# A change to a kernel

A Trainium2 kernel in Tile. Each change is traced through the code before it is run; then its result is given, and at the end why.

## The inputs

From the reference program:

~~~python
D_MODEL = 1024
BATCH = 1
SEQ = 512
DEPTH = 1
D_INNER = 2 * D_MODEL
SSD_HEAD_DIM = 64
SSD_HEADS = D_INNER // SSD_HEAD_DIM
SSD_GROUPS = 4
SSD_HEADS_PER_GROUP = SSD_HEADS // SSD_GROUPS
SSD_STATE = 128
CONV_WIDTH = 4
CHUNK = 128
XBC_WIDTH = D_INNER + 2 * SSD_GROUPS * SSD_STATE
DT_MIN = 0.001
DT_MAX = 0.1
POOL_WINDOWS = (2, 4, 8, 16)
POOL_GROUPS = len(POOL_WINDOWS)
POOL_WIDTH = D_MODEL
POOL_GROUP_WIDTH = POOL_WIDTH // POOL_GROUPS
N_BRANCHES = 2
D_FF = 4 * D_MODEL
N_MOD = 6
NORM_EPS = 1e-5
IN_SPLITS = (D_INNER,
             D_INNER + XBC_WIDTH,
             D_INNER + XBC_WIDTH + SSD_HEADS,
             D_INNER + XBC_WIDTH + SSD_HEADS + POOL_WIDTH)
IN_COLS = IN_SPLITS[-1] + N_BRANCHES * D_MODEL
ML_H = 4
ML_HD = D_MODEL // 8
ML_W = ML_H * ML_HD
ML_CONV = 4
ML_CHUNK = 64
ATT_H = 8
ATT_KV = 2
ATT_HD = 64
ATT_W = ATT_H * ATT_HD
WINDOW = 128
ATT_BLOCK = WINDOW
ROPE_THETA = 10000.0
MIX_W = ML_W + ATT_W
D_FF_2 = 2816
FFN_CONV = 3
def setup_inputs(seed=0):
    out = dict(first_inputs(seed))
    for name, value in second_inputs(seed + 1).items():
        if name != "x":
            out[name + "_2"] = value
    return out
def setup_inputs(seed=0):
    import zlib
    import numpy as np
    out = dict(_drawn_inputs(seed))
    spreads = {}
    factors = {'b_ada': 2.996,
     'conv_b': 8.0,
     'd_skip': 3.982,
     'ssd_norm_w': 3.702,
     'pre_mix_g_2': 4.133,
     'ml_conv_b_2': 64.0,
     'ml_i_b_2': 200.0,
     'ml_norm_g_2': 7.549,
     'attn_sinks_2': 4.611,
     'attn_norm_g_2': 4.135,
     'post_mix_g_2': 3.939,
     'pre_ffn_g_2': 2.952,
     'ffn_conv_b_2': 7.444,
     'post_ffn_g_2': 3.82}
    for name, (base, spread) in spreads.items():
        noise = np.random.default_rng([zlib.crc32(name.encode()), seed]).standard_normal(out[name].shape)
        drawn = base * np.exp(spread * noise) if base else spread * noise
        out[name] = __import__('jax').numpy.asarray(drawn.astype(out[name].dtype))
    for name, factor in factors.items():
        out[name] = (out[name] * factor).astype(out[name].dtype)
    return out
~~~

## The kernel

This version passes the check below. Parts that the changes do not touch are left out, as marked.

~~~python
from contextlib import ExitStack
import concourse.bass as bass
import concourse.tile as tile
from concourse import mybir
from concourse._compat import with_exitstack
F32 = mybir.dt.float32
F32R = mybir.dt.float32r
AF = mybir.ActivationFunctionType
ALU = mybir.AluOpType
AX = mybir.AxisListType
PSUM = bass.MemoryType.PSUM
P = 128
S = 512
D = 1024
NCH = 4
NEG = -1.0e30
C_ID, C_TRI, C_STR, C_LAST, C_NEG, C_ATT, C_CNT, C_COS, C_SIN = (
    0, 128, 256, 384, 512, 640, 896, 960, 1088)
C_W = 1216
@with_exitstack
def hybrid_kernel(
    ctx: ExitStack,
    tc: tile.TileContext,
    x, c, w_ada, b_ada, norm_mix_w, w_in, conv_w, conv_b, dt_bias, a_log, d_skip, ssd_norm_w,
    w_branch_ssd, pool_w, pool_scale, w_branch_pool, w_out, norm_mlp_w, w_up, w_down,
    norm_final_w, c_2, w_ada_2, b_ada_2, pre_mix_g_2, w_in_2, ml_conv_w_2, ml_conv_b_2,
    ml_i_b_2, ml_f_b_2, ml_norm_g_2, attn_sinks_2, attn_norm_g_2, w_out_2, post_mix_g_2,
    pre_ffn_g_2, w_up_2, ffn_conv_w_2, ffn_conv_b_2, w_down_2, post_ffn_g_2,
    consts,
    out,
):
    nc = tc.nc
    V, SC, G, PE = nc.vector, nc.scalar, nc.gpsimd, nc.tensor
    act = SC.activation
    dma = nc.sync.dma_start
    cp = ctx.enter_context(tc.tile_pool(name="cp", bufs=1))
    up = ctx.enter_context(tc.tile_pool(name="up", bufs=UB))
    wp = ctx.enter_context(tc.tile_pool(name="wp", bufs=WB))
    sp = ctx.enter_context(tc.tile_pool(name="sp", bufs=2))
    pp = ctx.enter_context(tc.tile_pool(name="pp", bufs=4, space=PSUM))
    def U(name, dt=F32):
        return up.tile([P, 512], dt, tag="u", name=name)
    def U129(name):
        return up.tile([P, 4, 129], F32, tag="u", name=name)
    def PS(name):
        return pp.tile([P, 512], F32, tag="ps", name=name)
    def PG(name):
        return pp.tile([P, 512], F32, tag="pg", name=name)
    def RAW(shape):
        return wp.tile(shape, F32, tag="raw", name="wraw", bufs=RB)
    def const(name, shape, dt=F32):
        return cp.tile(shape, dt, tag=name, name=name)
    def small(name, shape, dt=F32, bufs=2):
        return sp.tile(shape, dt, tag=name, name=name, bufs=bufs)
    def f(t):
        return t.bitcast(F32)
    def rows(a):
        if len(a.shape) == 1:
            return a.rearrange("(j p) -> j p", p=P)
        if len(a.shape) == 2:
            return a.rearrange("o (j p) -> (o j) p", p=P)
        return a.rearrange("o k (j p) -> (o k j) p", p=P)
    def stage(parts):
        raw = small("colraw", [P, P])
        o = 0
        for a in parts:
            dma(out=raw[o:o + a.shape[0]], in_=a)
            o += a.shape[0]
        return raw, o
    def columns(name, staged):
        raw, n = staged
        ps = PS("colps")
        PE.transpose(ps[:, 0:n], raw[0:n], ident[0:n, 0:n])
        t = const(name, [P, n])
        act(out=t, in_=ps[:, 0:n], func=AF.Copy)
        return t
    K = const("consts", [P, C_W])
    dma(out=K[:, 0:C_LAST], in_=consts[:, 0:C_LAST])
    stA = stage([rows(a) for a in (c, c_2, norm_mix_w, b_ada)])
    xa = x.rearrange("o (t p) (q n) -> p (o t) q n", p=P, n=512)
    X = []
    for t in range(NCH):
        row = []
        for q in range(2):
            u = U("x")
            dma(out=u, in_=xa[:, t, q])
            row.append(u)
        X.append(row)
    ident = K[:, C_ID:C_ID + P]
    tri = K[:, C_TRI:C_TRI + P]
    strict = K[:, C_STR:C_STR + P]
    last = K[:, C_LAST:C_LAST + P]
    ones = const("ones", [P, P])
    G.memset(ones, 1.0)
    mhalf = const("mhalf", [P, 16])
    G.memset(mhalf, -0.5)
    colA = columns("colA", stA)
    nm_col, ba_col = colA[:, 16:24], colA[:, 24:72]
    tc16 = small("tc16", [P, 16])
    act(out=tc16, in_=colA[:, 0:16], func=AF.Tanh, scale=0.5)
    csil = const("csil", [P, 16])
    V.scalar_tensor_tensor(out=csil, in0=tc16, scalar=1.0, in1=colA[:, 0:16], op0=ALU.add, op1=ALU.mult)
    V.tensor_scalar(out=csil, in0=csil, scalar1=0.5, scalar2=None, op0=ALU.mult)
    mod = [const("mod1", [P, 48]), const("mod2", [P, 48])]
    ada_w, bcol = [w_ada, w_ada_2], [ba_col, None]
    def ada_part(ci, srcs):
        n = len(srcs)
        kn = 8 // n
        acc = U("adacc2")[:, 0:n * P] if n > 1 else small("adacc", [P, P], bufs=ADB)
        for k0 in range(0, 8, kn):
            raw = RAW([P, kn, n * P])
            for i, col in enumerate(srcs):
                dma(out=raw[:, :, i * P:(i + 1) * P],
                    in_=ada_w[ci][0, k0 * P:(k0 + kn) * P, col * P:(col + 1) * P].rearrange("(k p) n -> p k n", p=P))
            for k in range(kn):
                s_ = csil[:, 8 * ci + k0 + k:8 * ci + k0 + k + 1]
                if k0 + k == 0:
                    V.tensor_scalar(out=acc, in0=raw[:, k], scalar1=s_, scalar2=None, op0=ALU.mult)
                else:
                    V.scalar_tensor_tensor(out=acc, in0=raw[:, k], scalar=s_, in1=acc, op0=ALU.mult, op1=ALU.add)
        def close():
            ps = PS("adaps")
            for i, col in enumerate(srcs):
                PE.matmul(ps[:, i:i + 1], lhsT=acc[:, i * P:(i + 1) * P], rhs=ones[:, 0:1], start=True, stop=True)
                V.tensor_tensor(out=mod[ci][:, col:col + 1], in0=ps[:, i:i + 1], in1=bcol[ci][:, col:col + 1], op=ALU.add)
        return close
    ada_todo = [(0, 16 + i) for i in range(8)] + [(0, 32 + i) for i in range(8)] + [(0, 24 + i) for i in range(8)] \
        + [(0, 40 + i) for i in range(8)] + [(1, i) for i in range(48)]
    pump_rate = [0, 0]
    ada_open = []
    def pump():
        pump_rate[1] += 1
        if ada_todo and pump_rate[0] and pump_rate[1] % pump_rate[0] == 0:
            ada_next()
    def ada_close(n):
        while len(ada_open) > n:
            ada_open.pop(0)()
    def ada_next(hold=False):
        if not hold:
            ada_close(1)
        elif len(ada_open) >= ADB - 2 or not ada_todo:
            return
        ci, col = ada_todo.pop(0)
        ada_open.append(ada_part(ci, [col]))
    def ada_until(ci, sec):
        while ada_todo and any(t == (ci, sec * 8 + i) for t in ada_todo for i in range(8)):
            ada_next()
        ada_close(0)
    def cols_to_rows(name, col):
        res = []
        for q in range(2):
            dg = U("dg")
            for j in range(4):
                V.tensor_scalar(out=dg[:, j * P:(j + 1) * P], in0=ident, scalar1=col[:, q * 4 + j:q * 4 + j + 1],
                                scalar2=None, op0=ALU.mult)
            ps = PS("rowps")
            PE.matmul(ps, lhsT=ones, rhs=dg, start=True, stop=True)
            t = U(name)
            act(out=t, in_=ps, func=AF.Copy)
            res.append(t)
        return res
    def gain_col(name, scale, w_col, n=8):
        t = const(name, [P, n])
        V.scalar_tensor_tensor(out=t, in0=scale, scalar=1.0, in1=w_col, op0=ALU.add, op1=ALU.mult)
        return t
    def hilo(raw, shape):
        hi = wp.tile(shape, F32R, tag="hi", name="whi")
        lo = wp.tile(shape, F32R, tag="lo", name="wlo")
        act(out=hi, in_=raw, func=AF.Copy)
        V.tensor_tensor(out=lo, in0=raw, in1=f(hi), op=ALU.subtract)
        return hi, lo
    def split_w(parts, kt=8):
        with tc.high_priority(offset=AHEAD):
            res = load_w(parts, kt)
        for _ in range(0, kt, 4):
            pump()
        return res
    def load_w(parts, kt):
        res = []
        for k0 in range(0, kt, 4):
            kn = min(4, kt - k0)
            raw = RAW([P, kn, 256])
            o = 0
            for a in parts:
                m = a.shape[-1]
                dma(out=raw[:, :, o:o + m], in_=a[k0 * P:(k0 + kn) * P].rearrange("(k p) n -> p k n", p=P))
                o += m
            hi, lo = hilo(raw[:, :, 0:o], [P, kn, o])
            res += [(hi[:, k], lo[:, k]) for k in range(kn)]
        return res
    def gemm_a(w, m, acts, n0=0, n1=S, ps=None):
        ps = ps or PG("ga")
        n = len(acts)
        i = 0
        for (wh, wl), (h, l) in zip(w, acts):
            for a, b in ((wh, h), (wh, l), (wl, h)):
                PE.matmul(ps[:, n0:n1], lhsT=a[:, m * P:(m + 1) * P], rhs=b[:, n0:n1], start=i == 0, stop=i == 3 * n - 1)
                i += 1
        return ps
# ... lines 200 to 202 left out
        held = []
        def mm(k, hi, lo, ts):
            h, l = acts[k]
            for t in ts:
                for j, (a, b) in enumerate(((h, hi), (h, lo), (l, hi))):
                    PE.matmul(pss[t][:, 0:ncols], lhsT=a[:, t * P:(t + 1) * P], rhs=b,
                              start=k == 0 and j == 0, stop=k == n - 1 and j == 2)
# ... lines 210 to 221 left out
    def gemm_full(wmat, acts, evac, tail=4, groups=((0, 1), (2, 3))):
        pss = [[PG("gb"), PS("gb")] for _ in range(NCH)]
        n = len(acts)
        tail = min(tail, n)
        held = []
        def mm(i, w, ts):
            for t in ts:
                h, l = (a[:, t * P:(t + 1) * P] for a in acts[i][1])
                for j, (a, b) in enumerate(((h, 0), (h, 1), (l, 0))):
                    for q in range(2):
                        PE.matmul(pss[t][q], lhsT=a, rhs=w[b][:, q * 512:(q + 1) * 512],
                                  start=i == 0 and j == 0, stop=i == n - 1 and j == 2)
        for i in range(n):
            k = acts[i][0]
            raw = RAW([P, 1024])
            dma(out=raw, in_=wmat[k * P:(k + 1) * P, :])
            w = hilo(raw, [P, 1024])
            if i % 2 and i < n - tail:
                ada_next(True)
            if i < n - tail:
                mm(i, w, range(NCH))
            else:
                mm(i, w, groups[0])
                held.append((i, w))
        evac(groups[0], pss)
        for ts in groups[1:]:
            for i, w in held:
                mm(i, w, ts)
            evac(ts, pss)
    def pair(name):
        return U(name + "h", F32R), U(name + "l", F32R)
    def split(src, p, scale=1.0):
        act(out=p[0], in_=src, func=AF.Copy)
        V.tensor_tensor(out=p[1], in0=src, in1=f(p[0]), op=ALU.subtract)
    def rsqrt(ss, n, eps, name):
        v = small(name + "v", [P, ss.shape[-1]])
        V.tensor_scalar(out=v, in0=ss, scalar1=1.0 / n, scalar2=eps, op0=ALU.mult, op1=ALU.add)
        r = small(name + "r", [P, ss.shape[-1]])
        G.tensor_tensor(out=r, in0=v, in1=mhalf[:, 0:ss.shape[-1]], op=ALU.pow)
        return r
    def row_ss(X, t):
        ss = small("nss", [P, 2], bufs=4)
        for q in range(2):
            j = U("njunk")
            act(out=j, in_=X[t][q], func=AF.Square, accum_out=ss[:, q:q + 1])
        s1 = small("ns1", [P, 1], bufs=4)
        V.tensor_tensor(out=s1, in0=ss[:, 0:1], in1=ss[:, 1:2], op=ALU.add)
        return s1
    def x_hat(X, t, r):
        row = []
        for q in range(2):
            u = U("nx")
            V.tensor_scalar(out=u, in0=X[t][q], scalar1=r, scalar2=None, op0=ALU.mult)
            row.append(u)
        return row
    def h_tile(xh, j, p, ts, gc, bc, on_act=False, bank=PS):
# ... lines 278 to 283 left out
        if on_act:
            act(out=tmp[:, 0:w], in_=ps[:, 0:w], func=AF.Identity, scale=gc, bias=bc)
            act(out=p[0][:, o], in_=tmp[:, 0:w], func=AF.Copy)
        else:
            act(out=p[0][:, o], in_=ps[:, 0:w], func=AF.Identity, scale=gc, bias=bc)
            V.tensor_scalar(out=tmp[:, 0:w], in0=ps[:, 0:w], scalar1=gc, scalar2=bc, op0=ALU.mult, op1=ALU.add)
        V.tensor_tensor(out=p[1][:, o], in0=tmp[:, 0:w], in1=f(p[0])[:, o], op=ALU.subtract)
    def norm_pair(X, H, ts, eps, gcol, bcol, bank=PS):
        xh = {}
        for t in ts:
            xh[t] = x_hat(X, t, rsqrt(row_ss(X, t), D, eps, "n"))
        for j in range(8):
            h_tile(xh, j, H[j], ts, gcol[:, j:j + 1], bcol[:, j:j + 1], bank=bank)
    def first_tiles(ws, acts):
        pss = [PG("ga") for _ in range(4)]
        for n0 in (0, 256):
            for i in range(4):
                gemm_a(ws[i // 2], i % 2, acts, n0, n0 + 256, pss[i])
        return pss
    def conv(ps, name, cols, taps, b):
        o = U(name)
        act(out=o, in_=ps, func=AF.Identity, scale=cols[taps - 1], bias=b)
        for d in range(1, taps):
            V.scalar_tensor_tensor(out=o[:, d:], in0=ps[:, 0:S - d], scalar=cols[taps - 1 - d],
                                   in1=o[:, d:], op0=ALU.mult, op1=ALU.add)
        return o
    def silu2(u):
        t = U("silt")
        act(out=t, in_=u, func=AF.Tanh)
        V.scalar_tensor_tensor(out=u, in0=t, scalar=1.0, in1=u, op0=ALU.add, op1=ALU.mult)
# ... lines 314 to 329 left out
    H = [pair("h") for _ in range(8)]
# ... lines 331 to 341 left out
        raw = RAW([P, 768])
# ... lines 343 to 347 left out
        hi, lo = hilo(raw, [P, 768])
# ... lines 349 to 365 left out
    def bcast_row(name, a):
        n = a.shape[-1]
        t = const(name, [P, n])
        dma(out=t, in_=a.rearrange("o n -> (o n)").partition_broadcast(P))
        return t
# ... lines 371 to 376 left out
    dma(out=gb_row[:, 4:8], in_=ml_f_b_2.rearrange("o n -> (o n)").partition_broadcast(P))
    nega = const("nega", [P, 32])
    act(out=nega, in_=alog_row, func=AF.Exp)
    V.tensor_scalar(out=nega, in0=nega, scalar1=-1.0, scalar2=None, op0=ALU.mult)
    dsk_col = const("dskc", [P, 16])
    V.tensor_copy(out=dsk_col[0:64], in_=dsk_row[0:64].rearrange("p (j r) -> p j r", r=2)[:, :, 0])
    V.tensor_copy(out=dsk_col[64:128], in_=dsk_row[64:128].rearrange("p (j r) -> p j r", r=2)[:, :, 1])
    ones_r = const("ones_r", [P, P], F32R)
    V.tensor_copy(out=ones_r, in_=ones)
    strict_r = const("strict_r", [P, P], F32R)
    V.tensor_copy(out=strict_r, in_=strict)
    ident_r = const("ident_r", [P, P], F32R)
    V.tensor_copy(out=ident_r, in_=ident)
    pend = []
    def later(fn):
        pend.append(fn)
    def settle(n=0):
        while len(pend) > n:
            pend.pop(0)()
    dtT = U("dtT")
    act(out=dtT[0:32], in_=fps[0][0:32], func=AF.Copy)
    def xbc_tile(ps, j, dst, key):
        src = U("xraw")
        act(out=src, in_=ps, func=AF.Copy)
        def finish():
            u = conv(src, "xs", [colB[:, k * 24 + j:k * 24 + j + 1] for k in range(4)], 4, colB[:, 96 + j:97 + j])
            silu2(u)
            dst[key] = u
        later(finish)
    XBC = {0: {}}
    xbc_tile(fps[1], 16, XBC[0], "B")
    xbc_tile(fps[2], 20, XBC[0], "C")
    for i in range(3):
        xbc_tile(fps[3 + i], i, XBC[0], i)
    w3 = wi[:, 2432:2560]
    def xbc_items(g):
        d = XBC.setdefault(g, {})
        st = {}
        def bc(m):
            if m == 0:
                st["w"] = split_w([wi[:, 4096 + g * P:4096 + (g + 1) * P], wi[:, 4608 + g * P:4608 + (g + 1) * P]])
            xbc_tile(gemm_a(st["w"], m, H), 16 + 4 * m + g, d, "BC"[m])
            settle(1)
        def xs_(i):
            if i % 2 == 0:
                st["w"] = split_w([wi[:, 2048 + g * 512 + i * P:2048 + g * 512 + (i + 2) * P]])
            xbc_tile(gemm_a(st["w"], i % 2, H), g * 4 + i, d, i)
            settle(1)
        return [lambda m=m: bc(m) for m in range(2)] + [lambda i=i: xs_(i) for i in range(4)]
    w = split_w([w3])
    xbc_tile(gemm_a(w, 0, H), 3, XBC[0], 3)
    settle(5)
    PT = [None] * 8
    def pool_in(ps, q, j):
        u = U("pu")
        act(out=u, in_=ps, func=AF.Copy)
        def finish():
            win = 2 << q
            s_ = u
            step = 1
            while step < win:
                n_ = U("pw")
                V.tensor_copy(out=n_[:, 0:step], in_=s_[:, 0:step])
                V.tensor_tensor(out=n_[:, step:], in0=s_[:, step:], in1=s_[:, 0:S - step], op=ALU.add)
                s_ = n_
                step *= 2
            V.tensor_tensor(out=s_[:, 0:16], in0=s_[:, 0:16], in1=K[:, C_CNT + q * 16:C_CNT + (q + 1) * 16], op=ALU.mult)
            V.scalar_tensor_tensor(out=s_[:, 16:], in0=s_[:, 16:], scalar=1.0 / win, in1=u[:, 16:],
                                   op0=ALU.mult, op1=ALU.subtract)
            V.tensor_tensor(out=s_[:, 0:16], in0=s_[:, 0:16], in1=u[:, 0:16], op=ALU.subtract)
            PT[j] = pair("p")
            split(s_, PT[j])
        later(finish)
    for q in (3, 2, 1, 0):
        w = split_w([wi[:, 5152 + q * 256:5152 + (q + 1) * 256]])
        for m in range(2):
            pool_in(gemm_a(w, m, H), q, 2 * q + m)
            settle(5)
    GP = []
    def pool_items(q):
        st = {}
        def gate(m):
            if m == 0:
                st["g"] = split_w([wi[:, 7200 + q * 256:7200 + (q + 1) * 256]])
                st["w"] = split_w([w_branch_pool[0, :, q * 256:(q + 1) * 256]])
            st[m] = U("gp")
            act(out=st[m], in_=gemm_a(st["g"], m, H), func=AF.Tanh, scale=0.5)
        def out_(m):
            t = st[m]
            V.scalar_tensor_tensor(out=t, in0=t, scalar=1.0, in1=gemm_a(st["w"], m, PW), op0=ALU.add, op1=ALU.mult)
            GP.append(t)
        return [it for m in range(2) for it in (lambda m=m: gate(m), lambda m=m: out_(m))]
    pool_early = pool_items(0) + pool_items(1)
    for i in (0, 2, 4, 6):
        pool_early[i]()
        settle(4 - i // 2)
    settle()
    ps = PS("dtps")
    for cc in range(NCH):
        PE.transpose(ps[:, cc * 32:(cc + 1) * 32], dtT[0:32, cc * P:(cc + 1) * P], ident[0:32, 0:32])
    y = U("dty")[:, 0:128]
    V.tensor_tensor(out=y.rearrange("p (c h) -> p c h", h=32), in0=ps[:, 0:128].rearrange("p (c h) -> p c h", h=32),
                    in1=dtb_row.unsqueeze(1).to_broadcast([P, 4, 32]), op=ALU.add)
    lp = log1p_exp_negabs(y, 128, "dt")
    dt = const("dt", [P, 128])
    V.scalar_tensor_tensor(out=dt, in0=y, scalar=0.0, in1=lp, op0=ALU.max, op1=ALU.add)
    a = const("a", [P, 128])
    V.tensor_tensor(out=a.rearrange("p (c h) -> p c h", h=32), in0=dt.rearrange("p (c h) -> p c h", h=32),
                    in1=nega.unsqueeze(1).to_broadcast([P, 4, 32]), op=ALU.mult)
    ahr = U("ahr", F32R)[:, 0:128]
    act(out=ahr, in_=a, func=AF.Copy)
    ah = const("ah", [P, 128])
    act(out=ah, in_=f(ahr), func=AF.Copy)
    al = const("al", [P, 128])
    V.tensor_tensor(out=al, in0=a, in1=ah, op=ALU.subtract)
    ps = PS("decps")
    PE.matmul(ps[:, 0:128], lhsT=strict, rhs=a, start=True, stop=True)
    PE.matmul(ps[:, 128:256], lhsT=ones, rhs=a, start=True, stop=True)
    dec = const("dec", [P, 256])
    act(out=dec, in_=ps[:, 0:256], func=AF.Exp)
    dS = const("dS", [P, 128])
    V.tensor_tensor(out=dS, in0=dec[:, 0:128], in1=dt, op=ALU.mult)
    cdec = dec[:, 128:256]
    PW = []
    for q in range(4):
        w = split_w([pool_w[0, q]], 2)
        for m in range(2):
            ps = gemm_a(w, m, PT[2 * q:2 * q + 2])
            sc = psc_col[:, 2 * q + m:2 * q + m + 1]
            p = pair("pw")
            act(out=p[0], in_=ps, func=AF.Copy, scale=sc)
            V.scalar_tensor_tensor(out=p[1], in0=ps, scalar=sc, in1=f(p[0]), op0=ALU.mult, op1=ALU.subtract)
            PW.append(p)
    for i in (1, 3, 5, 7):
        pool_early[i]()
    pump_rate[0] = 2
    hd = lambda t: t.rearrange("p (h d) -> p h d", d=64)
    YS = []
    def ssd_decay(g, cc, st):
        d = XBC[g]
        CA, xs = d["C"], [d[i] for i in range(4)]
        h0 = cc * 32 + g * 8
        cs = slice(cc * P, (cc + 1) * P)
        if cc == 0:
            BA = d["B"]
            ps = PS("btps")
            for k in range(NCH):
                PE.transpose(ps[:, k * P:(k + 1) * P], BA[:, k * P:(k + 1) * P], ident)
            st["BT"] = U("BT")
            act(out=st["BT"], in_=ps, func=AF.Copy)
            ps = PS("scps")
            for k in range(NCH):
                PE.matmul(ps[:, k * P:(k + 1) * P], lhsT=BA[:, k * P:(k + 1) * P], rhs=CA[:, k * P:(k + 1) * P],
                          start=True, stop=True)
            st["scm"] = U("scm")
            V.tensor_tensor(out=st["scm"].rearrange("p (c l) -> p c l", l=P), in0=ps.rearrange("p (c l) -> p c l", l=P),
                            in1=tri.unsqueeze(1).to_broadcast([P, 4, P]), op=ALU.mult)
            st["prev"] = None
            yield
        scm = st["scm"]
        ps = PS("xtps")
        for j in range(4):
            PE.transpose(ps[:, j * P:(j + 1) * P], xs[j][:, cs], ident)
        xdt = U("xdt")
        V.tensor_tensor(out=hd(xdt), in0=hd(ps), in1=dt[:, h0:h0 + 8].unsqueeze(2).to_broadcast([P, 8, 64]), op=ALU.mult)
        xdd = None
        if cc < 3:
            xdd = U("xdd")
            V.tensor_tensor(out=hd(xdd), in0=hd(ps), in1=dS[:, h0:h0 + 8].unsqueeze(2).to_broadcast([P, 8, 64]), op=ALU.mult)
        M, CE = [], []
        for q in range(2):
            yield
            mvh, mvl = U("mvh", F32R), U("mvl", F32R)
            for mv, src in ((mvh, ah), (mvl, al)):
                for i in range(4):
                    hh = h0 + q * 4 + i
                    act(out=mv[:, i * P:(i + 1) * P], in_=tri, func=AF.Copy, scale=src[:, hh:hh + 1])
            ps = PS("segps")
            PE.matmul(ps, lhsT=strict_r, rhs=mvh, start=True, stop=False)
            PE.matmul(ps, lhsT=strict_r, rhs=mvl, start=False, stop=True)
            E = U("E")
            act(out=E, in_=ps, func=AF.Exp)
            e3 = E.rearrange("p (h l) -> p h l", l=P)
            V.tensor_tensor(out=e3, in0=e3, in1=scm[:, cs].unsqueeze(1).to_broadcast([P, 4, P]), op=ALU.mult)
            M.append(E)
            if cc:
                ps = PS("acps")
                PE.matmul(ps, lhsT=ones_r, rhs=mvh, start=True, stop=False)
                PE.matmul(ps, lhsT=ones_r, rhs=mvl, start=False, stop=True)
                E = U("EC")
                act(out=E, in_=ps, func=AF.Exp)
                e3 = E.rearrange("p (h l) -> p h l", l=P)
                V.tensor_tensor(out=e3, in0=e3, in1=CA[:, cs].unsqueeze(1).to_broadcast([P, 4, P]), op=ALU.mult)
                CE.append(E)
        st[cc] = xdt, xdd, M, CE
        yield
    def ssd_out(g, cc, st):
        xs = [XBC[g][i] for i in range(4)]
        h0 = cc * 32 + g * 8
        cs = slice(cc * P, (cc + 1) * P)
        prev = st["prev"]
        xdt, xdd, M, CE = st.pop(cc)
        ps = PS("yps")
        for j in range(4):
            for r in range(2):
                hh = 2 * j + r
                PE.matmul(ps[r * 64:(r + 1) * 64, j * P:(j + 1) * P], lhsT=xdt[:, hh * 64:(hh + 1) * 64],
                          rhs=M[hh // 4][:, (hh % 4) * P:(hh % 4 + 1) * P], start=True, stop=cc == 0)
            if cc:
                for r in range(2):
                    hh = 2 * j + r
                    PE.matmul(ps[r * 64:(r + 1) * 64, j * P:(j + 1) * P], lhsT=prev[:, hh * 64:(hh + 1) * 64],
                              rhs=CE[hh // 4][:, (hh % 4) * P:(hh % 4 + 1) * P], start=False, stop=True)
        if cc < 3:
            ps2 = PS("stps")
            PE.matmul(ps2, lhsT=st["BT"][:, cs], rhs=xdd, start=True, stop=True)
            s_ = U("st")
            if cc == 0:
                act(out=s_, in_=ps2, func=AF.Copy)
            else:
                V.tensor_tensor(out=hd(s_), in0=hd(prev), in1=cdec[:, h0:h0 + 8].unsqueeze(2).to_broadcast([P, 8, 64]), op=ALU.mult)
                V.tensor_tensor(out=s_, in0=s_, in1=ps2, op=ALU.add)
# ... lines 599 to 612 left out
        V.tensor_tensor(out=sq[0], in0=sq[0], in1=sq[2], op=ALU.add)
        yield
        ps = PS("ssps")
        for cc in range(NCH):
            PE.matmul(ps[:, cc:cc + 1], lhsT=sq[0][:, cc * P:(cc + 1) * P], rhs=ones[:, 0:1], start=True, stop=True)
        r = rsqrt(ps[:, 0:4], P * len(tiles), eps, "g")
        dg = U("dg")
        for cc in range(NCH):
            V.tensor_scalar(out=dg[:, cc * P:(cc + 1) * P], in0=ident, scalar1=r[:, cc:cc + 1], scalar2=None, op0=ALU.mult)
        yield
        ps = PS("rbps")
        PE.matmul(ps, lhsT=ones, rhs=dg, start=True, stop=True)
        for j, t in enumerate(tiles):
            V.tensor_tensor(out=t, in0=t, in1=ps, op=ALU.mult)
            wc = wcol[:, j:j + 1]
            p = pair(name)
            act(out=p[0], in_=t, func=AF.Copy, scale=wc)
            V.scalar_tensor_tensor(out=p[1], in0=t, scalar=wc, in1=f(p[0]), op0=ALU.mult, op1=ALU.subtract)
            res.append(p)
        yield
    def z_items(g):
        st = {}
        def z(j):
            if j % 2 == 0:
                st["w"] = split_w([wi[:, g * 512 + j * P:g * 512 + (j + 2) * P]])
            ps = gemm_a(st["w"], j % 2, H)
            t = U("zt")
            act(out=t, in_=ps, func=AF.Tanh, scale=0.5)
            V.scalar_tensor_tensor(out=t, in0=t, scalar=1.0, in1=ps, op0=ALU.add, op1=ALU.mult)
            y_ = XBC[g][j]
            V.scalar_tensor_tensor(out=y_, in0=t, scalar=0.5, in1=y_, op0=ALU.mult, op1=ALU.mult)
        return [lambda j=j: z(j) for j in range(4)]
    def branch_items(g):
        st = {}
        def br(j):
            if j % 2 == 0:
                st["w"] = split_w([w_branch_ssd[0, g * 512:(g + 1) * 512, j * P:(j + 2) * P]], 4)
            ps = gemm_a(st["w"], j % 2, YT[g])
            if g == 0:
                u = U("ys")
                act(out=u, in_=ps, func=AF.Copy)
                YS.append(u)
            else:
                V.tensor_tensor(out=YS[j], in0=YS[j], in1=ps, op=ALU.add)
        return [lambda j=j: br(j) for j in range(8)]
    def gate_items(base, dst):
        st = {}
        def gate(j):
            if j % 2 == 0:
                st["w"] = split_w([wi[:, base + j * P:base + (j + 2) * P]])
            t = U("gate")
            act(out=t, in_=gemm_a(st["w"], j % 2, H), func=AF.Tanh, scale=0.5)
            dst.append(t)
        return [lambda j=j: gate(j) for j in range(8)]
    def norm_items(g):
        YT[g] = []
        return staged(rms_stages([XBC[g][j] for j in range(4)], 1e-5, ssdn_col[:, g * 4:g * 4 + 4], "y", YT[g]), 3)
    def weave(stages, items):
        total, done, items = sum(c_ for c_, _ in items), 0.0, list(items)
        for i, s_ in enumerate(stages):
            s_()
            while items and (i == len(stages) - 1 or done + 0.5 * items[0][0] <= total * (i + 1) / len(stages)):
                c_, it = items.pop(0)
                it()
                done += c_
    def costed(c_, items):
        return [(c_, it) for it in items]
    def take(items, share):
        total, done, res = sum(c_ for c_, _ in items), 0.0, []
        while items and done + 0.5 * items[0][0] <= total * share:
            done += items[0][0]
            res.append(items.pop(0))
        return res
    def staged(gen, n):
        return [lambda: next(gen) for _ in range(n)]
    YT, GS = {}, []
    sts = [{} for _ in range(4)]
    def decay_stages(k):
        g, cc = divmod(k, 4)
        if cc == 0:
            settle()
        return staged(ssd_decay(g, cc, sts[g]), 3 if cc else 4)
    for s_ in decay_stages(0):
        s_()
    late = pool_items(2) + pool_items(3)
    for g in range(4):
        fill = costed(5, xbc_items(g + 1) + late if g < 3 else gate_items(6176, GS))
        if g == 3:
            late, fill = [it for _, it in fill[4:]], fill[:4]
        else:
            late = []
        if g:
            n1, n2, n3 = costed(0, norm_items(g - 1))
            fill = costed(5, z_items(g - 1)) + [n1] + fill[:2] + [n2] + fill[2:4] + [n3] + fill[4:6] \
                + costed(2.5, branch_items(g - 1)) + fill[6:]
        for cc in range(NCH):
            k = g * 4 + cc
            stages = (decay_stages(k + 1) if k < 15 else []) + staged(ssd_out(g, cc, sts[g]), 2)
            weave(stages, take(fill, 1 / (4 - cc)))
        if g:
            del XBC[g - 1]
    ada_until(0, 2)
    GM = cols_to_rows("gm", mod[0][:, 16:24])
    MX = []
    def mix(q):
        V.scalar_tensor_tensor(out=GS[q], in0=GS[q], scalar=1.0, in1=YS[q], op0=ALU.add, op1=ALU.mult)
        V.tensor_tensor(out=GS[q], in0=GS[q], in1=GP[q], op=ALU.add)
        p = pair("mx")
        act(out=p[0], in_=GS[q], func=AF.Copy, scale=0.5)
        V.scalar_tensor_tensor(out=p[1], in0=GS[q], scalar=0.5, in1=f(p[0]), op0=ALU.mult, op1=ALU.subtract)
        MX.append(p)
    n1, n2, n3 = norm_items(3)
    for it in z_items(3) + [n1] + late[:2] + [n2] + late[2:3] + [n3] + late[3:]:
        it()
    for q, it in enumerate(branch_items(3)):
        it()
        mix(q)
    ada_until(0, 4)
    ada_until(0, 3)
    g_f = gain_col("gc_f", mod[0][:, 32:40], nf_col)
    sh_f = mod[0][:, 24:32]
    X = [[None, None] for _ in range(NCH)]
    for t in range(NCH):
        for q in range(2):
            X[t][q] = U("x")
            dma(out=X[t][q], in_=xa[:, t, q])
    H = [pair("h") for _ in range(8)]
    def evac_mix(ts, pss):
        for t in ts:
            for q in range(2):
                tmp = U("tmp")
                V.tensor_tensor(out=tmp, in0=pss[t][q], in1=GM[q], op=ALU.mult)
                V.tensor_tensor(out=X[t][q], in0=X[t][q], in1=tmp, op=ALU.add)
        norm_pair(X, H, ts, 1e-5, g_f, sh_f)
    gemm_full(w_out[0], list(enumerate(MX)), evac_mix)
    pump_rate[0] = 1
    X3, H2 = [[None, None] for _ in range(NCH)], []
    for half in range(2):
        HID = []
        def hidden(ps):
            r = U("relu")
            act(out=r, in_=ps, func=AF.Relu)
            V.tensor_tensor(out=r, in0=r, in1=r, op=ALU.mult)
            p = pair("hid")
            split(r, p)
            HID.append(p)
        for q in range(8):
            c0 = half * 2048 + q * 256
            w = split_w([w_up[0, :, c0:c0 + 256]])
            if half == 0 and q == 0:
                wf = w
                continue
            if half == 0 and q == 1:
                for ps in first_tiles([wf, w], H):
                    hidden(ps)
                continue
            for m in range(2):
                hidden(gemm_a(w, m, H))
        if half == 0:
            ada_until(0, 5)
            GF = cols_to_rows("gf", mod[0][:, 40:48])
        else:
            ada_until(1, 0)
            ada_until(1, 1)
            gc1 = gain_col("gc1", mod[1][:, 8:16], pm_col)
            sh1 = mod[1][:, 0:8]
            NF = []
            for q in range(2):
                u = U("nf")
# ... lines 782 to 798 left out
    H = H2
    w2 = w_in_2[0]
    GT = const("GT", [P, 32])
    Qr = [U("q") for _ in range(NCH)]
    KV = [U("kv") for _ in range(NCH)]
    def ev1(t, ps):
        V.tensor_tensor(out=GT[:, t * 8:(t + 1) * 8], in0=ps[:, 0:8], in1=gb_row, op=ALU.add)
        act(out=Qr[t][:, 0:504], in_=ps[:, 8:512], func=AF.Copy)
    def ev2(t, ps):
        V.tensor_copy(out=Qr[t][:, 504:512], in_=ps[:, 0:8])
        act(out=KV[t][:, 0:256], in_=ps[:, 8:264], func=AF.Copy)
    gemm_b(w2, H, 2048, 512, ev1, ((0, 1), (2, 3)))
    gemm_b(w2, H, 2560, 264, ev2)
    gf = small("gf", [P, 16], bufs=1)
    gi = small("gi", [P, 16], bufs=1)
    gt3 = GT.rearrange("p (c e) -> p c e", e=8)
    V.tensor_copy(out=gi.rearrange("p (c h) -> p c h", h=4), in_=gt3[:, :, 0:4])
# ... lines 816 to 827 left out
    LS, FT, MT = U("LS"), U("FT"), U("MT")
# ... lines 829 to 837 left out
    V.tensor_copy(out=mtok, in_=ps[:, 0:16])
    mnt = small("mnt", [P, 16], bufs=1)
    V.tensor_scalar(out=mnt, in0=mtok, scalar1=-1.0, scalar2=None, op0=ALU.mult)
    expm = const("expm", [P, 16])
# ... lines 842 to 846 left out
    PE.matmul(ps[:, 48:64], lhsT=last, rhs=mtok, start=True, stop=True)
    mnew = small("mnew", [P, 20], bufs=1)
    V.memset(mnew[:, 0:4], 0.0)
    V.tensor_copy(out=mnew[:, 4:20], in_=ps[:, 48:64])
    ew = small("ew", [P, 48], bufs=1)
    V.tensor_tensor(out=ew[:, 0:16], in0=ps[:, 0:16], in1=mnew[:, 0:16], op=ALU.add)
    V.tensor_tensor(out=ew[:, 0:16], in0=ew[:, 0:16], in1=mtok, op=ALU.subtract)
# ... lines 854 to 859 left out
    KS = 128.0 ** -0.5
# ... lines 861 to 866 left out
    QK = []
    VX = [U129("vx") for t in range(NCH)]
    OG = [U("og") for _ in range(NCH)]
    def qk_pair(q):
        w = split_w([w2[:, q * 256:(q + 1) * 256]])
        for m in range(2):
            j = q * 2 + m
            cols = [colC[:, k * 8 + j:k * 8 + j + 1] for k in range(4)]
            u = conv(gemm_a(w, m, H), "qk", cols, 4, colC[:, 32 + j:33 + j])
            silu2(u)
            QK.append(u)
    def evv(t, ps):
        act(out=VX[t][:, :, 0:128], in_=ps.rearrange("p (h d) -> p h d", d=P), func=AF.Copy)
        V.memset(VX[t][:, :, 128:129], 1.0)
    def evo(t, ps):
        act(out=OG[t], in_=ps, func=AF.Tanh, scale=0.5)
        V.tensor_scalar(out=OG[t], in0=OG[t], scalar1=0.5, scalar2=0.5, op0=ALU.mult, op1=ALU.add)
    QT = [U("qT") for _ in range(4)]
    KT = [U("kT") for _ in range(2)]
    OA = [U("oa") for _ in range(4)]
# ... lines 887 to 889 left out
        def rope(src, n, dst1, dst2):
            rc, rs = U("rc"), U("rs")
            s3 = src.rearrange("p (h d) -> p h d", d=32)
            c3 = rc[:, 0:n * 64].rearrange("p (h d) -> p h d", d=32)
            q3 = rs[:, 0:n * 64].rearrange("p (h d) -> p h d", d=32)
            V.tensor_tensor(out=c3, in0=s3, in1=cos.unsqueeze(1).to_broadcast([P, 2 * n, 32]), op=ALU.mult)
            V.tensor_tensor(out=q3, in0=s3, in1=sin.unsqueeze(1).to_broadcast([P, 2 * n, 32]), op=ALU.mult)
            c4 = rc[:, 0:n * 64].rearrange("p (h e d) -> p h e d", e=2, d=32)
            q4 = rs[:, 0:n * 64].rearrange("p (h e d) -> p h e d", e=2, d=32)
            for o1, o2 in zip(dst1, dst2):
                V.tensor_tensor(out=o1, in0=c4[:, :, 0], in1=q4[:, :, 1], op=ALU.subtract)
                V.tensor_tensor(out=o2, in0=c4[:, :, 1], in1=q4[:, :, 0], op=ALU.add)
# ... lines 902 to 916 left out
    def att_stages(b):
        k0 = (b - 1) * P if b else 0
        nk = 2 * P if b else P
        mo = C_ATT if b else C_ATT + P
        mx = small("amx", [P, 8])
        sm = {}
        for hq in range(2):
# ... lines 924 to 937 left out
            yield
        nm = small("anm", [P, 8])
        V.scalar_tensor_tensor(out=nm, in0=mx, scalar=0.125, in1=sink_row, op0=ALU.mult, op1=ALU.max)
        es = small("aes", [P, 8])
        V.tensor_tensor(out=es, in0=sink_row, in1=nm, op=ALU.subtract)
        V.tensor_scalar(out=nm, in0=nm, scalar1=-1.0, scalar2=None, op0=ALU.mult)
        act(out=es, in_=es, func=AF.Exp)
        den = small("aden", [P, 8])
        for h in range(8):
            u = sm[h]
# ... lines 948 to 977 left out
    HM = [U("hm") for _ in range(NCH)]
    blk = ident[0:4, 0:4].unsqueeze(2).to_broadcast([4, 4, P])
    mst = {"C": None}
    def ml_stages(cc):
        Cst = mst["C"]
        cs = slice(cc * P, (cc + 1) * P)
        MV = U("MV")
# ... lines 985 to 999 left out
        E = U("mE")
# ... lines 1001 to 1006 left out
        if cc < 3:
# ... lines 1008 to 1015 left out
            for i in range(2):
# ... lines 1017 to 1021 left out
                if cc == 0:
                    act(out=Cn[:, i * 2:i * 2 + 2], in_=p3, func=AF.Copy)
                else:
                    for r_ in range(2):
                        h = i * 2 + r_
# ... lines 1027 to 1049 left out
        yield
        dn = small("mdn", [P, 4])
        for i in range(2):
            V.scalar_tensor_tensor(out=dn[:, i * 2:i * 2 + 2], in0=tot[i][:, :, 128], scalar=-1.0,
                                   in1=tot[i][:, :, 128], op0=ALU.mult, op1=ALU.max)
        V.tensor_tensor(out=dn, in0=dn, in1=expm[:, cc * 4:cc * 4 + 4], op=ALU.max)
        V.reciprocal(out=dn, in_=dn)
        ss = small("mss", [P, 4])
        for h in range(4):
            j_ = U("mjunk")
# ... lines 1060 to 1069 left out
    def evac_att(q):
        def ev(t, ps):
            part[t][q] = U("wpart")
            act(out=part[t][q], in_=ps, func=AF.Copy)
        return ev
# ... lines 1075 to 1090 left out
    def post(src, t, GG, before=None):
        if before is not None:
            for q in range(2):
                V.tensor_tensor(out=before[t][q], in0=src[t][q], in1=before[t][q], op=ALU.add)
            src = before
        r = rsqrt(row_ss(src, t), D, 1e-6, "n")
        for q in range(2):
            y = U("py")
            V.scalar_tensor_tensor(out=y, in0=src[t][q], scalar=r, in1=GG[q], op0=ALU.mult, op1=ALU.mult)
            V.tensor_tensor(out=X[t][q], in0=X[t][q], in1=y, op=ALU.add)
    A = [staged(att_stages(b), 5) for b in range(4)]
    M = [staged(ml_stages(cc), 4) for cc in range(4)]
    def run(*stages):
        for s_ in stages:
            s_()
    AT = []
# ... lines 1107 to 1119 left out
    gemm_b(w2, H, 1024, 512, evv)
    run(A[3][0], A[3][1], A[2][3], A[2][4], A[3][2])
    run(M[0][0])
    gemm_b(w2, H, 1536, 512, evo)
    run(A[3][3], A[3][4], M[0][1], M[1][0], n_att[0], M[0][2], M[1][1], n_att[1], M[0][3], M[2][0], n_att[2])
    gemm_b(wo2[512:1024], AT, 0, 512, evac_att(0))
    run(M[1][2], M[2][1], M[1][3], M[3][0], M[2][2])
    ml_rows(0)
    gemm_b(wo2[512:1024], AT, 512, 512, evac_att(1))
    run(M[3][1], M[2][3], M[3][2])
    ada_until(1, 2)
    ada_until(1, 4)
    ada_until(1, 3)
    sc2 = mod[1][:, 32:40]
    gc2 = gain_col("gc2", sc2, pf_col)
    sh2 = mod[1][:, 24:32]
    g1_col = const("g1_col", [P, 8])
    V.tensor_tensor(out=g1_col, in0=mod[1][:, 16:24], in1=pmix_col, op=ALU.mult)
    G1 = cols_to_rows("g1", g1_col)
    run(M[3][3])
    ml_rows(1)
    H = [pair("h") for _ in range(8)]
    wo = []
    for k in range(4):
        raw = RAW([P, 1024])
        dma(out=raw, in_=wo2[k * P:(k + 1) * P, :])
        wo.append(hilo(raw, [P, 1024]))
    for ts, bank in (((0, 1), PG), ((2, 3), PS)):
        pss = {t: [bank("go"), bank("go")] for t in ts}
        for k in range(4):
            for t in ts:
                h, l = (a_[:, t * P:(t + 1) * P] for a_ in MT2[k])
                for j, (a_, b_) in enumerate(((h, 0), (h, 1), (l, 0))):
                    for q in range(2):
                        PE.matmul(pss[t][q], lhsT=a_, rhs=wo[k][b_][:, q * 512:(q + 1) * 512],
                                  start=k == 0 and j == 0, stop=k == 3 and j == 2)
        for t in ts:
            post(pss, t, G1, part)
        norm_pair(X, H, ts, 1e-6, gc2, sh2, bank)
    pump_rate[0] = 2
    def ffn_cols(j):
        return [colD[:, j:j + 1], colD[:, 44 + j:45 + j], colE[:, j:j + 1]], colE[:, 44 + j:45 + j]
    acts = []
    def hidden2(i, psg, psv):
        cols, b = ffn_cols(i)
        gg = conv(psg, "gg", cols, 3, b)
        act(out=gg, in_=gg, func=AF.Gelu_apprx_tanh)
        cols, b = ffn_cols(22 + i)
        vv = conv(psv, "vv", cols, 3, b)
        V.tensor_tensor(out=gg, in0=gg, in1=vv, op=ALU.mult)
        p = pair("f")
        split(gg, p)
        acts.append((i, p))
    part = [[None, None] for _ in range(NCH)]
    def evac_part(ts, pss):
        for t in ts:
            for q in range(2):
                part[t][q] = U("py")
                act(out=part[t][q], in_=pss[t][q], func=AF.Copy)
    for i in range(22):
        if i == 11:
            gemm_full(w_down_2[0], acts, evac_part)
            acts = []
        w = split_w([w_up_2[0, :, i * P:(i + 1) * P], w_up_2[0, :, 2816 + i * P:2816 + (i + 1) * P]])
        if i == 0:
            wf = w
        elif i == 1:
            pss = first_tiles([wf, w], H)
            hidden2(0, pss[0], pss[1])
            hidden2(1, pss[2], pss[3])
        else:
            hidden2(i, gemm_a(w, 0, H), gemm_a(w, 1, H))
    ada_until(1, 5)
    g2_col = const("g2_col", [P, 8])
    V.tensor_tensor(out=g2_col, in0=mod[1][:, 40:48], in1=pffn_col, op=ALU.mult)
    G2 = cols_to_rows("g2", g2_col)
    def evac_out(ts, pss):
        for t in ts:
            post(pss, t, G2, part)
            for q in range(2):
                dma(out=out[0, t * P:(t + 1) * P, q * 512:(q + 1) * 512], in_=X[t][q])
    gemm_full(w_down_2[0], acts, evac_out, groups=((0, 1), (2,), (3,)))
AHEAD = 0
UB = 64
ADB = 10
WB = 5
RB = 4
_INS = ['x', 'c', 'w_ada', 'b_ada', 'norm_mix_w', 'w_in', 'conv_w', 'conv_b', 'dt_bias', 'a_log', 'd_skip',
        'ssd_norm_w', 'w_branch_ssd', 'pool_w', 'pool_scale', 'w_branch_pool', 'w_out', 'norm_mlp_w', 'w_up',
        'w_down', 'norm_final_w', 'c_2', 'w_ada_2', 'b_ada_2', 'pre_mix_g_2', 'w_in_2', 'ml_conv_w_2',
        'ml_conv_b_2', 'ml_i_b_2', 'ml_f_b_2', 'ml_norm_g_2', 'attn_sinks_2', 'attn_norm_g_2', 'w_out_2',
        'post_mix_g_2', 'pre_ffn_g_2', 'w_up_2', 'ffn_conv_w_2', 'ffn_conv_b_2', 'w_down_2', 'post_ffn_g_2']
def shape_constants():
    import numpy as np
    k = np.zeros((P, C_W), np.float32)
    r = np.arange(P)
    k[:, C_ID:C_ID + P] = np.eye(P)
    k[:, C_TRI:C_TRI + P] = r[:, None] <= r[None, :]
    k[:, C_STR:C_STR + P] = r[:, None] > r[None, :]
    k[P - 1, C_LAST:C_LAST + P] = 1.0
    k[:, C_NEG:C_NEG + P] = np.where(r[None, :] < r[:, None], NEG, 0.0)
    k[:, C_ATT:C_ATT + P] = np.where(r[None, :] > r[:, None], 0.0, NEG)
    k[:, C_ATT + P:C_ATT + 2 * P] = np.where(r[None, :] <= r[:, None], 0.0, NEG)
    for q in range(4):
        k[:, C_CNT + q * 16:C_CNT + (q + 1) * 16] = 1.0 / np.minimum(np.arange(1, 17), 2 << q)
    inv = np.float32(10000.0) ** (-np.arange(32, dtype=np.float32) / np.float32(32))
    ang = np.arange(S, dtype=np.float32)[:, None] * inv[None, :].astype(np.float32)
    k[:, C_COS:C_COS + P] = np.cos(ang).reshape(4, P, 32).transpose(1, 0, 2).reshape(P, P)
    k[:, C_SIN:C_SIN + P] = np.sin(ang).reshape(4, P, 32).transpose(1, 0, 2).reshape(P, P)
    return k
def kernel(**inputs):
    import numpy as _np
    import concourse.bacc as _bacc
    import concourse.tile as _tile
    from concourse import mybir as _mybir
    from concourse.bass_utils import run_bass_kernel_spmd as _run
    nc = _bacc.Bacc("TRN2", target_bir_lowering=False, num_devices=1)
    arrays, args = {}, []
    given = [(n, _np.ascontiguousarray(inputs[n])) for n in _INS] + [("consts", shape_constants())]
    for name, arr in given:
        arrays[f"in_{name}_dram"] = arr
        args.append(nc.dram_tensor(f"in_{name}_dram", arr.shape, _mybir.dt.from_np(arr.dtype), kind="ExternalInput").ap())
    out = nc.dram_tensor("out_0_dram", (1, S, D), F32, kind="ExternalOutput").ap()
    with _tile.TileContext(nc) as tc:
        hybrid_kernel(tc, *args, out)
    res = _run(nc, [arrays], core_ids=[0])
    return res.results[0]["out_0_dram"]
~~~

## The check

Each version is built for the chip and then run in the instruction-level simulator with its race detector on. The run must end, and the outputs must be finite and agree with the reference within bounds. A version can fail by a data race, a semaphore race, a deadlock, NaN or inf, wrong values, a read of memory that it has not written, or a refusal by the build. The simulator fills memory that was never written with NaN and refuses most reads of bytes that still belong to an earlier tile. Tile gives a tile its slot at its first write; tiles of one tag take their slots in the order in which the code first writes them, while other ready work may be reordered; a deadlock over slots is found when the kernel is built. The race detector takes semaphore waits and drains, with what follows from them, as order. Queue order serves between TensorE's matmuls and transposes, except in the row-tile case below; on another engine it does not order a compute instruction's write after an earlier compute instruction's read, whatever the distance. It also counts as data races, when nothing orders them, two engines on one PSUM bank and 32-partition quadrant, reads included; two matmuls from different row tiles of one tiling mode into one bank and quadrant; and two Pool instructions in which different Q7 cores both read or both write the same 16 partitions, the cores being counted from each operand's start partition. A wait on an engine's compute instruction covers its earlier compute instructions. Most reads of SBUF or PSUM bytes last written under another tensor's name are refused, padding included.

## Change 1, to the kernel above

~~~diff
--- before.py
+++ after.py
@@ -106,7 +106,7 @@
     def ada_part(ci, srcs):
         n = len(srcs)
         kn = 8 // n
-        acc = U("adacc2")[:, 0:n * P] if n > 1 else small("adacc", [P, P], bufs=ADB)
+        acc = small("adacc2", [P, 2 * P]) if n > 1 else small("adacc", [P, P], bufs=ADB)
         for k0 in range(0, 8, kn):
             raw = RAW([P, kn, n * P])
             for i, col in enumerate(srcs):
@@ -466,10 +466,11 @@
             V.scalar_tensor_tensor(out=t, in0=t, scalar=1.0, in1=gemm_a(st["w"], m, PW), op0=ALU.add, op1=ALU.mult)
             GP.append(t)
         return [it for m in range(2) for it in (lambda m=m: gate(m), lambda m=m: out_(m))]
-    pool_early = pool_items(0) + pool_items(1)
-    for i in (0, 2, 4, 6):
-        pool_early[i]()
-        settle(4 - i // 2)
+    outs = [pool_items(q) for q in range(4)]
+    for q in range(4):
+        for m in range(2):
+            outs[q][2 * m]()
+            settle(4 - q)
     settle()
     ps = PS("dtps")
     for cc in range(NCH):
@@ -507,8 +508,8 @@
             act(out=p[0], in_=ps, func=AF.Copy, scale=sc)
             V.scalar_tensor_tensor(out=p[1], in0=ps, scalar=sc, in1=f(p[0]), op0=ALU.mult, op1=ALU.subtract)
             PW.append(p)
-    for i in (1, 3, 5, 7):
-        pool_early[i]()
+    for it in (outs[0][1], outs[0][3], outs[1][1], outs[1][3]):
+        it()
     pump_rate[0] = 2
     hd = lambda t: t.rearrange("p (h d) -> p h d", d=64)
     YS = []
@@ -694,7 +695,7 @@
         return staged(ssd_decay(g, cc, sts[g]), 3 if cc else 4)
     for s_ in decay_stages(0):
         s_()
-    late = pool_items(2) + pool_items(3)
+    late = [outs[2][1], outs[2][3], outs[3][1], outs[3][3]]
     for g in range(4):
         fill = costed(5, xbc_items(g + 1) + late if g < 3 else gate_items(6176, GS))
         if g == 3:
@@ -1201,7 +1202,7 @@
     gemm_full(w_down_2[0], acts, evac_out, groups=((0, 1), (2,), (3,)))
 AHEAD = 0
 UB = 64
-ADB = 10
+ADB = 6
 WB = 5
 RB = 4
 _INS = ['x', 'c', 'w_ada', 'b_ada', 'norm_mix_w', 'w_in', 'conv_w', 'conv_b', 'dt_bias', 'a_log', 'd_skip',
~~~

### Trace

1. The diff, hunk by hunk.
 - `ada_part`: for `n > 1`, `acc` moves from pool `up`, tag "u" (64 slots), to pool `sp`, tag "adacc2", `[P, 2 * P]`, default `bufs=2`.
 - Early pool gates: `outs` holds four item lists, one per q. All eight `gate` items now run before the dt section, with `settle(4 - q)` after each. The `gate` of m = 0 loads `st["g"]` and `st["w"]` through `split_w`, which touches tags "raw" (RB = 4), "hi" and "lo" (WB = 5).
 - After the PW loop: the four `out_` items of q = 0, 1 run, as before.
 - `late`: now the four `out_` items of q = 2, 3, without gates.
 - `ADB`: 10 becomes 6, which sets the "adacc" slots and the limit in `ada_next(hold=True)`.

2. Hunk 1. Is `[P, 2 * P]` the right width? The printed caller `ada_next` passes `[col]`, so n = 1 and the "adacc" branch is taken there. The callers with several sources lie in left-out lines (`ada_todo` starts at section 2, so sections 0 and 1 are opened there). For n = 2, `acc` is `[P, 256]` and the slices `acc[:, i * P:(i + 1) * P]` fit. Whether n can be 4, and how many `close` calls stay open against two slots, is not printed. First write of `acc` is the `V.tensor_scalar` at `k0 + k == 0`, and the later `scalar_tensor_tensor` reads follow it. Nothing is decided here.

3. Space. "adacc" drops from 10 × 512 B to 6 × 512 B, which is 2048 B less per partition. "adacc2" adds 2 × 1024 B, which is 2048 B more. The net is zero, so a space refusal does not follow.

4. `ADB = 6`. With `hold=True`, `ada_next` returns when `len(ada_open) >= 4`, so at most four accumulators are open. Without hold, `ada_close(1)` leaves one before a new one opens. Peak open is four, below six slots. `ada_close` emits the closing matmul before the next reuse. This closes within the printed lines.

5. `settle` in the new loop. `gate` appends nothing to `pend`. The pool input loop ends with `settle(5)`, so at most five finishers remain; the limits 4, 4, 3, 3, 2, 2, 1, 1 and then the plain `settle()` drain them. PT[j] is therefore written before the PW loop. GP order is q = 0, 0, 1, 1 and then 2, 2, 3, 3 from `late`, so `GP[q]` in `mix` still matches. Values are not disturbed by the index changes.

6. Question: do the "hi" and "lo" slots suffice for four loaded but unused `st["w"]`? `load_w` with kt = 8 makes `k0` = 0 and 4, so each `split_w` takes two "hi" and two "lo" tiles. The pool is `wp` with `bufs=WB`, and `hilo` passes no `bufs`, so each tag has five slots. `w_branch_pool[0, :, q*256:(q+1)*256]` is loaded with the default kt = 8, so each q keeps two "hi" and two "lo" until both its `out_` items have run their matmuls.

7. First trip, q = 0. Number the "hi" slots 1 to 5. `st["g"]` takes 1 and 2; `st["w"]` takes 3 and 4. The gate matmuls for m = 0 and m = 1 read only g and H, after which 1 and 2 come free. Held: 3 and 4 by w0.

8. Second trip, q = 1. Free are 1, 2, 5. `st["g"]` takes two, say 5 and 1. The first w1 tile takes 2. The second w1 tile must wait for a g1 tile. The gates of q = 1 need only g1 and H, not w1, so they can proceed as other ready work; the g1 tiles are released and the second w1 tile takes 5. Held: 3, 4 (w0) and 2, 5 (w1). One slot, 1, is free. This agrees with the passing code: there the next "hi" writes are the `split_w([pool_w[0, q]], 2)` tiles, kt = 2, one tile each, which pass through that single slot one after the other, so that WB = 5 is just enough.

9. Middle trip, q = 2, new in this place. `st["g"]` needs two "hi" tiles. The first, k = 0 to 3, takes slot 1. The second, k = 4 to 7, needs another slot. Who could release one?
 - Slot 1 itself: its tile is read by `gemm_a(st["g"], m, H)` for m = 0 and m = 1. The matmuls on the second g2 tile are not needed to read the first one, so perhaps slot 1 can be released once both m have done their first-half matmuls.
 That possibility has to be followed, since the two gates use separate PSUM tiles (`PG`, four "pg" slots). `gemm_a` emits all 24 matmuls of m = 0 before those of m = 1. If TensorE work of m = 1 were pulled ahead of the waiting second half of m = 0, slot 1 would come free and the second g2 tile could be placed.

10. That escape does not save the version. Even granting it for g2, the next "hi" tiles in written order are the two of w2. With w0 and w1 on four slots, the first w2 tile would take the fifth once g2 is done. The second w2 tile then finds all five slots held by w0, w0, w1, w1 and w2.

11. What releases those five? Each is last read by `gemm_a(st["w"], m, PW)` in `out_`. The earliest `out_` calls are `outs[0][1]` and `outs[0][3]`, which read `PW`. The `PW` pairs are made by `gemm_a(w, m, PT[2 * q:2 * q + 2])` with `w = split_w([pool_w[0, q]], 2)`. Those `pool_w` splits need a "hi" and a "lo" slot of the same tags, and their first writes come after those of g2, w2, g3 and w3. Tiles of one tag are first written in code order, so they cannot overtake the second w2 tile.

12. The cycle is closed: the second w2 tile (or already the second g2 tile) waits for a w0 or w1 release; that waits for `out_` of q = 0 or 1; that waits for PW; PW waits for a `pool_w` "hi" tile; and this stands behind the waiting tile in its tag. `lo` repeats the same count. No reordering of ready work breaks it, as every holder waits on PW. `AHEAD = 0` in `high_priority` changes no order of first writes.

13. Last trip, q = 3: it would need two more held "hi" for w3, so eight held w tiles in all against five slots. It is not reached.

14. Remaining places. The four extra `gp` tiles take "u" slots earlier; their total cannot be formed with lines left out. PE operands and dtypes of the moved calls are unchanged. The left-out callers of `ada_part` stay undecided.

15. Weighing. The slot cycle on "hi"/"lo" is certain on every schedule, and it is found while the kernel is built, before any value is computed. The unseen `ada_part` callers are only a possibility. The forecast is a deadlock over slots found at build.

Verdict before the run: it deadlocks (chance of passing: 2 in 100).

### Result

The version deadlocked.

~~~text
DeadlockException: Deadlock detected!
Tile whi_1337 (needed by I-1339, InstActivation from kernel.py::169) is waiting for a slot of tag 'hi' of pool 'wp' (bufs=5); all of that tag's slots are held by whi_1146, whi_1152, whi_1240, whi_1246, whi_1331.
Tile wraw_1426 (needed by I-1427, InstDMACopy from kernel.py::186) is waiting for a slot of tag 'raw' of pool 'wp' (bufs=4); all of that tag's slots are held by wraw_1335, wraw_1408, wraw_1414, wraw_1420.
If the tiles on a line above must be live at the same time, raise bufs= for their tag or give some of them another tag.
  line 1244, in kernel: with _tile.TileContext(nc) as tc:
~~~

## Trying a fix

Steps 10 to 12 found it. `whi_1337` is the second w2 tile; `whi_1146`, `whi_1152` (w0), `whi_1240`, `whi_1246` (w1) and `whi_1331` (first w2) hold the 5 "hi" slots. The `wraw_1426` line follows from it. Each branch weight must be loaded at its first `out_`.

~~~diff
--- before.py
+++ after.py
@@ -459,8 +459,9 @@
             if m == 0:
                 st["g"] = split_w([wi[:, 7200 + q * 256:7200 + (q + 1) * 256]])
-                st["w"] = split_w([w_branch_pool[0, :, q * 256:(q + 1) * 256]])
             st[m] = U("gp")
             act(out=st[m], in_=gemm_a(st["g"], m, H), func=AF.Tanh, scale=0.5)
         def out_(m):
+            if m == 0:
+                st["w"] = split_w([w_branch_pool[0, :, q * 256:(q + 1) * 256]])
             t = st[m]
             V.scalar_tensor_tensor(out=t, in0=t, scalar=1.0, in1=gemm_a(st["w"], m, PW), op0=ALU.add, op1=ALU.mult)
~~~

No branch weight is now held while PW is made: gate weights free their slots after two gates, and `pool_w` tiles follow. Each `out_` pair holds two of five slots. All eight gates stay early. The risk is the "u" tag: eight gp tiles beside H, PW and two decays come to about 65 of 64 in code order, but the late `out_` calls write no new "u" tile, so they can run ahead and release PW. Chance of passing: 77 in 100.

The patched version passed the check.

The run confirms that the slot cycle is gone, and the patch cures it; the patched version was not run on a chip. All eight gates stay early, but the w loads of q = 0 and 1 no longer precede the `PW` loop, as they did in the passing kernel. The try's "Each branch weight must be loaded at its first `out_`" is therefore too strict: that kernel holds the weights of q = 0 and 1 across the `PW` loop and passes, and it is the branch weights of q = 2 and 3 that exceed the five slots. No printed place shows the same slip. "About 65 of 64" leans on left-out lines and stays a guess, as does the reading of tile ids; the pass proves neither.

## Why change 1 failed

The deciding rule comes from the check's description: tiles of one tag are first written in code order, so a `pool_w` tile cannot pass a branch weight written earlier in the code.

Before the change only q = 0 and q = 1 were loaded ahead of `PW`. They held 2 × 2 = 4 tiles of "hi" and of "lo", and the fifth slot let the one-tile `pool_w` splits through.

On a chip. The build stops while the instructions are being ordered, so no program exists and nothing reaches a chip.

The trace in hindsight. Steps 10 to 12 decided it, and their count holds.

Step 13 is likely false in "It is not reached": by the ids, wraw_1408, wraw_1414 and wraw_1420 are q = 3 loads that already hold "raw" slots; what was not reached is that trip's "hi" tiles.

The message bears on the choice left open in steps 9 and 12: likely both g2 tiles were placed and the second w2 tile stopped.

Steps 2 and 14 left the `ada_part` callers open for lack of printed lines. The patched version keeps "adacc2" and `ADB = 6` and passes the check. The space sum of step 3, 2048 B each way, holds.

To carry over. When a hoisted item also loads weights for a later step, count the tiles of that tag held until the step, and check that every tile the step depends on is first written before the slots run out.
